# A change to a kernel

A Trainium2 kernel in raw Bass. Each change is traced through the code before it is run; then its result is given, and at the end why.

## The inputs

From the reference program:

~~~python
D_MODEL = 1024
BATCH = 1
SEQ = 512
DEPTH = 2
GRID_W = 64
CTX_LEN = 256
D_MIX = D_MODEL
D_RWKV = D_MIX // 4
RWKV_HEAD_DIM = 64
RWKV_HEADS = D_RWKV // RWKV_HEAD_DIM
DECAY_LORA = 64
ICL_LORA = 64
D_CONV = D_MIX // 4
CONV_WIDTH = 3
D_ATTN = D_MIX // 2
DIFF_HEAD_DIM = 64
DIFF_V_DIM = 2 * DIFF_HEAD_DIM
DIFF_HEADS = D_ATTN // DIFF_V_DIM
Q_BLOCK = 128
ROPE_THETA = 10000.0
ROPE_AXIS_DIM = DIFF_HEAD_DIM // 2
NORM_EPS = 1e-6
RWKV_GN_EPS = 64e-5
IN_SPLITS = (D_RWKV, D_RWKV, D_RWKV, DECAY_LORA, DECAY_LORA, ICL_LORA, ICL_LORA, D_RWKV,
             D_CONV, D_CONV, D_CONV, D_CONV,
             D_ATTN, D_ATTN, D_ATTN, D_ATTN)
D_IN = 4 * D_RWKV + 2 * DECAY_LORA + 2 * ICL_LORA + 4 * D_CONV + 4 * D_ATTN
CHUNK = 64
N_LEFT_CHUNKS = 8
BAND = (N_LEFT_CHUNKS + 1) * CHUNK
HEAD_DIM = 64
N_HEADS_A = 8
N_HEADS_B = 8
A_W = N_HEADS_A * HEAD_DIM
B_W = N_HEADS_B * HEAD_DIM
MIX_W = A_W + B_W
REL_CLIP = 256
LRU_WIDTH = D_MODEL
LRU_BLOCKS = 4
CONV_WIDTH_2 = 4
def setup_inputs(seed=0):
    out = dict(first_inputs(seed))
    for name, value in second_inputs(seed + 1).items():
        if name != "x":
            out[name + "_2"] = value
    return out
def setup_inputs(seed=0):
    import zlib
    import numpy as np
    out = dict(_drawn_inputs(seed))
    spreads = {}
    factors = {'rwkv_w_up': 5.761,
     'rwkv_ln_g': 3.906,
     'rwkv_ln_b': 30.235,
     'diff_subln_g': 2.734,
     'rg_b_a_2': 58.555,
     'rg_b_i_2': 27.394}
    for name, (base, spread) in spreads.items():
        noise = np.random.default_rng([zlib.crc32(name.encode()), seed]).standard_normal(out[name].shape)
        drawn = base * np.exp(spread * noise) if base else spread * noise
        out[name] = __import__('jax').numpy.asarray(drawn.astype(out[name].dtype))
    for name, factor in factors.items():
        out[name] = (out[name] * factor).astype(out[name].dtype)
    return out
~~~

## The kernel

This version passes the check below. Parts that the changes do not touch are left out, as marked.

~~~python
import itertools
import math
from contextlib import ExitStack
import numpy as np
import concourse.bass as bass
from concourse import mybir
ALU = mybir.AluOpType
ACT = mybir.ActivationFunctionType
AXX = mybir.AxisListType.X
F32 = mybir.dt.float32
F32R = mybir.dt.float32r
P = 128
D = 1024
NB = D // P
SEQ, CTX = 512, 256
TOK = SEQ + CTX
NT = TOK // P
DEPTH = 2
# ... lines 19 to 25 left out
C_CONV = 1280
# ... lines 27 to 32 left out
    at, out = start, {}
# ... lines 34 to 39 left out
def constant_columns():
    cols, parts = {}, []
    def put(name, a):
        cols[name] = (sum(p.shape[1] for p in parts), a.shape[1])
        parts.append(a.astype(np.float32))
# ... lines 45 to 52 left out
    for d in range(2):
        before = t[:, None] < s[None, :] if d == 0 else t[:, None] > s[None, :]
        put(f"seen{d}", np.concatenate([before, before | (t[:, None] == s[None, :])], 1))
    lev = []
    for j in range(6):
        for d in range(2):
            r, c = t[:, None] >> j, s[None, :] >> j
            same = (r >> 1) == (c >> 1)
            lev.append(same & ((r & 1) == 1) & ((c & 1) == 0) if d == 0 else same & ((r & 1) == 0) & ((c & 1) == 1))
# ... lines 62 to 74 left out
def build_program(nc, t, out):
    with ExitStack() as ctx:
# ... lines 77 to 86 left out
        hhi = place("hhi", [P, NB, TOK], F32R)
        hlo = place("hlo", [P, NB, TOK], F32R)
# ... lines 89 to 122 left out
        def S(name):
            if name not in sems:
                sems[name] = ctx.enter_context(nc.semaphore(name))
            return sems[name]
        totals = {}
        class Signal:
            def __init__(self, name, total):
                self.sem, self.base = S(name), totals.get(name, 0)
                totals[name] = self.base + total
            def at(self, n):
                return self.base + n
        SEGS = {TOK: [(0, 512), (512, TOK)], SEQ: [(0, 512)]}
        stages = []
        def add_stage(name, body, iters, ntok, rhs, outs):
            st = dict(name=name, body=body, iters=iters, ntok=ntok, rhs=rhs, outs=outs, U=len(body), no=len(outs))
            if stages:
                l = stages[-1]
                st["g0"], st["o0"] = l["g0"] + l["U"] * l["iters"], l["o0"] + l["no"] * l["iters"]
                l["next"] = body[0]
            else:
                st["g0"], st["o0"] = 0, 0
            st["next"] = None
            assert st["U"] % 2 == 0 and st["no"] % 2 == 0
            stages.append(st)
# ... lines 147 to 151 left out
        def turns(st):
            n, lo = st["iters"], 1 if st["g0"] == 0 or "ready" in st or "ramp" in st or "first" in st or "late" in st or "begun" in st else 0
# ... lines 154 to 168 left out
        def sp_stage(sp, st):
            def do(i, last):
                for u, (v, k0, kb, c0, cstep, o, first, fin) in enumerate(st["body"]):
                    g = i * st["U"] + (st["g0"] + u)
                    wait_pos(sp, S("w_split"), g - 1)
                    sp.dma_start(wraw[:, u % 2, 0:kb, :], v[:, k0:k0 + kb, bass.ds(i * cstep + c0, P)]) \
                        .then_inc(S(f"w_landed{u % 2}"), 16)
            run_turns(sp, st, do)
# ... lines 177 to 192 left out
        def split_and_evac(eng, which, part, st):
            def do(i, last):
                for u, desc in enumerate(st["body"]):
                    nxt = st["body"][(u + 1) % st["U"]]
                    if u == st["U"] - 1 and last:
                        nxt = st["next"]
                    if nxt is not None and not ("begun" in st and isinstance(i, int) and i == 0 and u == 0) and not ("ramp" in st and isinstance(i, int) and i == 0 and (u == 0 or "spare" in st)):
# ... lines 200 to 203 left out
                    if desc[7] and st["outs"][o][0] == which:
# ... lines 205 to 207 left out
                        if "begun" in st and isinstance(i, int) and i == 0:
# ... lines 209 to 216 left out
        def pe_ramp(pe, st, ramp, accs, rhs, n):
            pe.wait_ge(S("w_split"), st["g0"] + 2)
            for k in range(8):
                if k == 7:
                    ramp.pe_sum(pe, 7)
                pe.wait_ge(*ramp.ready(k))
# ... lines 223 to 232 left out
        def pe_stage(pe, st):
            def do(i, last):
# ... lines 235 to 238 left out
                for u, (v, k0, kb, c0, cstep, o, first, fin) in enumerate(st["body"]):
                    if "first" in st and isinstance(i, int) and i == 0 and u == 0:
                        st["first"](pe, st)
                        continue
                    if "begun" in st and isinstance(i, int) and i == 0:
                        st["begun"](pe, st, u)
# ... lines 245 to 249 left out
                    if first and not spare:
                        wait_pos(pe, S(f"evac_done{o % 2}"), i * (st["no"] // 2) + (st["o0"] // 2 + o // 2))
                    rhi, rlo = st["rhs"]
                    for s0, s1 in SEGS[st["ntok"]]:
                        acc = PW[o % 2][:, s0 + SEQ:s1 + SEQ] if spare else PW[o % 2][:, s0:s1]
                        for k in range(kb):
                            if "late" in st and isinstance(i, int) and i == 0 and (u, k) in st["late"]:
                                pe.wait_ge(*st["late"][u, k])
                            if "ready" in st and isinstance(i, int) and i == 0 and u == 0 and s0 == 0:
                                pe.wait_ge(*st["ready"](k))
                            a, b = first and k == 0, fin and k == kb - 1
                            pe.matmul(acc, wh[:, k, :], rhi[:, k0 + k, s0:s1], start=a, stop=False)
                            pe.matmul(acc, wl[:, k, :], rhi[:, k0 + k, s0:s1], start=False, stop=False)
                            last_mm = pe.matmul(acc, wh[:, k, :], rlo[:, k0 + k, s0:s1], start=False, stop=b)
                    last_mm.then_inc(S("w_used"), 1)
            run_turns(pe, st, do)
# ... lines 266 to 272 stand in the diff
                self.st = add_stage(name, self.body, 1, 0, rhs, [])
                self.segs = []
                for i, u in enumerate(units):
# ... lines 276 to 281 stand in the diff
                self.where = {(s[0], s[1]): i for i, s in enumerate(self.segs)}
            def chunks(self, u):
                return sum(u_["kb"] if s1 - s0 > 256 else u_["kb"] // 2 for u_ in [self.units[u]]
                           for s0, s1 in u_["segs"])
            def ks(self, i):
                u, j, s0, s1, last = self.segs[i]
                kb = self.units[u]["kb"]
                return [(k,) for k in range(kb)] if s1 - s0 > 256 else [(k, k + 1) for k in range(0, kb, 2)]
            def bank_of(self, i):
# ... lines 291 to 296 stand in the diff
                                                           else i // 2)),)
            def pe_ramp(self, e):
                rhi, rlo = self.rhs
                e.wait_ge(S("w_split"), self.st["g0"] + 2)
                for k in range(8):
                    e.wait_ge(*self.ready(k))
                    for i, (u, j, s0, s1, last) in enumerate(self.segs[:self.ramp]):
# ... lines 304 to 309 left out
                        elif k == 7:
                            ins.then_inc(self.full.sem, 1)
                    yield
                for _ in range(self.chunks(0) + self.chunks(1) - 8):
                    yield
            def evacuated(self, u, j=0):
                i = self.where[u, j]
                return self.free[i % 2].sem, self.free[i % 2].at(i // 2 + 1)
            def sp(self, sp):
                sp_stage(sp, self.st)
            def pe(self, e):
                rhi, rlo = self.rhs
                g0 = self.st["g0"]
                if self.ready:
                    yield from self.pe_ramp(e)
                for i, (u, j, s0, s1, last) in enumerate(self.segs):
                    if i < self.ramp:
                        continue
                    k0, kb = self.units[u]["k0"], self.units[u]["kb"]
                    acc = bank(i % 2)[:, 0:s1 - s0]
                    if j == 0:
                        e.wait_ge(S("w_split"), g0 + u + 1)
                    for wait in self.freed(i):
                        e.wait_ge(*wait)
                    for ks in self.ks(i):
                        for k in ks:
                            e.matmul(acc, whi[:, u % 2, k, :], rhi[:, k0 + k, s0:s1], start=k == 0, stop=False)
                            e.matmul(acc, wlo[:, u % 2, k, :], rhi[:, k0 + k, s0:s1], start=False, stop=False)
                            ins = e.matmul(acc, whi[:, u % 2, k, :], rlo[:, k0 + k, s0:s1], start=False, stop=k == kb - 1)
                        if ks[-1] == kb - 1:
                            if last:
                                ins.then_inc(S("w_used"), 1)
                            else:
                                ins.then_inc(self.full.sem, 1)
                        yield
            def after(self, u):
                if u + 1 < len(self.body):
                    return self.body[u + 1]
                return self.st["next"] if self.split_next else None
            def evac(self, a, i):
                u, j, s0, s1, last = self.segs[i]
                if last:
                    a.wait_ge(S("w_used"), self.st["g0"] + u + 1)
                else:
                    a.wait_ge(self.full.sem, self.full.at(self.full_before[i] + 1))
                self.units[u]["evac"](a, s0, s1, bank(self.bank_of(i))[:, 0:s1 - s0]).then_inc(self.free[i % 2].sem, 1)
            def act(self, a):
                for i, (u, j, s0, s1, last) in enumerate(self.segs):
                    for c in range(len(self.ks(i))):
                        if c == 0 and i:
                            self.evac(a, i - 1)
                        if c == 1 and j == 0 and not (self.ready and u == 0):
# ... lines 362 to 365 left out
                self.evac(a, len(self.segs) - 1)
                yield
            def dve(self, v):
                for i, (u, j, s0, s1, last) in enumerate(self.segs):
                    for c in range(len(self.ks(i))):
                        if c == 2 and j == 0 and not (self.ready and u == 0):
# ... lines 372 to 378 left out
        phases = []
        def phase(name, **engines):
            phases.append(engines)
# ... lines 382 to 418 left out
        def sp_rows(sp):
            def rows(i, at, ap, n):
                sp.dma_start(VR[at:at + n, i, :], ap).then_inc(S("vec_rows"), 16)
# ... lines 422 to 446 left out
            for l in range(DEPTH):
                sp.dma_start(lamb[:, l, :], t["diff_lambda"][l].rearrange("a b -> (a b)").unsqueeze(0)
                              .to_broadcast([P, 256])).then_inc(S("lam_rows"), 16)
        N_ROWS = 16 * (12 * DEPTH + 9)
        def sp_inputs(sp):
            for dst, src in ((const[:, 0:NEARLY], t["const"][:, 0:NEARLY]),
                             (crow[0:8, :], t["c"][0].rearrange("(k p) -> k p", p=P)),
                             (crow[8:16, :], t["c_ctx"].rearrange("(k p) -> k p", p=P))):
                sp.dma_start(dst, src).then_inc(S("first_inputs"), 16)
            for T in range(NT):
                src = t["x"][0, T * P:(T + 1) * P, :] if T < 4 else t["ctx"][0, (T - 4) * P:(T - 3) * P, :]
                sp.dma_start(xtok[:, T, :], src).then_inc(S(f"x_landed{T}"), 16)
            sp_rows(sp)
# ... lines 460 to 540 left out
        def dve_inputs(dve):
# ... lines 542 to 576 left out
            def low(b):
                dve.wait_ge(rooted.sem, rooted.at(b + 1))
                dve.tensor_tensor(hlo[:, b, :], htmp[:, b % 2, :], hhi[:, b, :].bitcast(F32), ALU.subtract) \
                   .then_inc(low_done.sem, 1)
            for b in range(NB):
                if b % 4 == 0:
                    dve_first_scales(dve, b // 4)
                for s, (s0, s1) in enumerate(SEGS[TOK]):
# ... lines 585 to 627 left out
        def act_inputs(act):
# ... lines 629 to 654 left out
            def rounded(b):
                act.wait_ge(S("h_scaled"), b + 1)
                act.activation(hhi[:, b, :], htmp[:, b % 2, :], ACT.Copy).then_inc(rooted.sem, 1)
# ... lines 658 to 676 left out
        def stream_phase(*sts, before=(), pe=None, dve=None, act=None):
            for what in ("ready", "first", "begun"):
                if before and what in before[-1]:
                    sts[0][what] = before[-1][what]
            def engine(which, stage, after):
                def run(e):
                    for part in before:
                        if which in part:
                            part[which](e)
                    for st in sts:
                        stage(e, st)
                    if after:
                        after(e)
                return run
            more = {"pool": lambda pool: [part["pool"](pool) for part in before if "pool" in part]} \
                if any("pool" in part for part in before) else {}
            phase(sts[0]["name"], sp=engine("sp", sp_stage, None), **more, pe=engine("pe", pe_stage, pe),
                  act=engine("act", lambda e, st: split_and_evac(e, "act", hi_part, st), act),
                  dve=engine("dve", lambda e, st: split_and_evac(e, "dve", lo_part, st), dve))
# ... lines 696 to 734 left out
        def post_norm(name, m, last, ntok, gcol):
            segs = SEGS[ntok]
# ... lines 737 to 742 left out
            def pe(e):
                for s0, s1 in segs:
                    ins = e.matmul(PW[2][:, s0:s1], ones, last[:, s0:s1], start=False, stop=True)
                ins.then_inc(summed.sem, 1)
                spin(e, 7, 24)
# ... lines 748 to 761 left out
        def pre_norm(name, ntok, gcol, shift, xnew=None, into=None):
            segs = SEGS[ntok]
            to_hi, to_lo = into or (hhi, hlo)
            ns = len(segs)
# ... lines 766 to 785 left out
            def pe(e):
                for b in range(NB):
                    e.wait_ge(made.sem, made.at(b + 1))
                    for s0, s1 in segs:
                        ins = e.matmul(PW[3][:, s0:s1], ones, sq[:, b % 2, s0:s1], start=b == 0, stop=b == NB - 1)
                    ins.then_inc(summed.sem, 1)
                spin(e, 5, 20)
# ... lines 793 to 810 left out
            return dict(pe=pe, act=act, dve=dve, ready=lambda k: (low_done.sem, low_done.at(k + 1)))
        class Ramp:
            def __init__(self, name, m, last, gpost, gpre, into):
                self.m, self.last, self.gpost, self.gpre, self.into = m, last, gpost, gpre, into
                spare = lambda j: xT[:, 2 * j:2 * j + 2, SEQ:TOK]
                self.root1, self.rstd, self.work = spare(0), spare(1), spare(2)
                self.sq = arena(f"sq_{name}", [P, 4, SEQ], off=57 * K1)
                self.tmp = arena(f"branch_{name}", [P, 2, SEQ], off=65 * K1)
                (self.summed1, self.rooted1, self.xnew, self.squared, self.summed,
                 self.rounded, self.low, self.rooted) = (Signal(n_, c) for n_, c in (
                     ("post_summed", 1), ("post_rooted", 1), ("post_x", NB), ("pre_squares", NB),
                     ("pre_summed", NB), ("pre_rounded", NB), ("pre_low", NB), ("pre_rooted", 1)))
            def ready(self, k):
# ... lines 824 to 826 left out
            def pe(self, e):
                e.matmul(PW[2][:, 0:SEQ], ones, self.last[:, 0:SEQ], start=False, stop=True).then_inc(self.summed1.sem, 1)
                spin(e, 7, 24)
# ... lines 830 to 873 left out
        def split_mix(ntok):
            hr, low_done = Signal("mix_rounded", NB), Signal("mix_low", NB)
            def act(a):
                for b in range(NB):
                    a.activation(hhi[:, b, 0:ntok], mix[:, b, 0:ntok], ACT.Copy).then_inc(hr.sem, 1)
# ... lines 879 to 883 left out
            return dict(act=act, dve=dve, ready=lambda k: (low_done.sem, low_done.at(k + 1)))
        def conv_mixer(l, full, before, late=None):
# ... lines 886 to 892 left out
            units = [dict(w=kview(t["w_in"][l]), k0=0, kb=8, col=C_CONV + P * j, segs=SEGS[n],
                          evac=put(j, ACT.Silu if j >= 6 else ACT.Copy)) for hp in range(2) for j in (2 + hp, 4 + hp, hp, 6 + hp)]
            dense = Dense(f"conv{l}", units, (hhi, hlo), ready=before[-1]["ready"])
            def evacuated(v, i):
                for j in range(len(units[i]["segs"])):
                    v.wait_ge(*dense.evacuated(i, j))
# ... lines 899 to 921 left out
            for i in range(8):
                for c in range(dense.chunks(i)):
                    order.append(("unit", i))
                    if i in (2, 6) and c == 3:
                        order.append(("conv", i // 4))
                    if i == 4 and c == 3:
                        order.append(("gated", 0))
                    if late and i and c == 2:
                        order.append(("turned", MFIRST + i - 1))
                    if late and c == 10:
                        order.append(("rows", MFIRST + i))
                    if late and i == 1 and c == 3:
                        order.append(("lambdas", 0))
            order.append(("unit", 8))
            if late:
                order.append(("turned", MFIRST + 7))
            order.append(("gated", 1))
            def pe_program(e):
                for part in before:
                    part["pe"](e)
                units_ = dense.pe(e)
                for name, i in order:
                    if name == "unit":
                        next(units_, None)
# ... lines 946 to 949 left out
            def act_program(a):
                for part in before:
                    part["act"](a)
                    if part is before[0] and not late:
                        hi_part(a, 0, dense.st, 1, dense.body[1])
                units_ = dense.act(a)
                for name, i in order:
                    if name == "unit":
                        next(units_, None)
                    elif name == "rows":
                        act_mod_rows(a, i)
            def dve_program(v):
                if not late:
                    lo_part(v, 0, dense.st, 1, dense.body[1])
                for part in before:
                    part["dve"](v)
                units_ = dense.dve(v)
                for name, i in order:
                    if name == "unit":
                        next(units_, None)
                    elif name == "conv":
                        dve_conv(v, i)
                    elif name == "gated":
# ... lines 973 to 978 left out
            def sp_program(sp):
                for part in before:
                    if "sp" in part:
                        part["sp"](sp)
                dense.sp(sp)
            phase(f"conv{l}", sp=sp_program, pe=pe_program, act=act_program, dve=dve_program,
                  **({"pool": pool_inputs} if late else {}))
        def attention(l, full):
            n = TOK if full else SEQ
            w = kview(t["w_in"][l])
            q, k, vch, vtok = (arena(f"a{n_}{l}", [P, 2, TOK], off=6 * j * K1) for j, n_ in enumerate("qkvt"))
# ... lines 990 to 998 left out
            HS = 6 if full else 4
            steps = [(h, qt) for h in range(4) for qt in range(HS)]
            ns = len(steps)
# ... lines 1002 to 1011 left out
            nf = 4 * (2 if full else 1)
            ns2 = 2 * ns - (8 if full else 0)
            sc_, mx, ex, cb_, tr, at, vt, vk, pv, osq, osum, ort, omix, roped = (
                Signal(f"attn_{nm}", c) for nm, c in (
                    ("scores", 2 * ns), ("max", 2 * ns), ("exps", 2 * ns), ("combined", ns), ("turned", ns2),
                    ("AT", ns2), ("vturn", 8), ("vtok", 8), ("out", nf), ("out_read", nf), ("sums", nf), ("root", nf),
                    ("normed", nf), ("roped", 8)))
            units = []
            for h in range(4):
                for j, (dest, c0, m) in enumerate(((q, C_AQ, n), (k, C_AK, TOK), (vch, C_AV, TOK))):
                    ev = ringed(dest, h, *((sc_, 2 * HS * (h - 1)), (sc_, 2 * HS * (h - 1)), (vt, 2 * (h - 1)))[j])
                    units.append(dict(w=w, k0=0, kb=8, col=c0 + P * h, segs=SEGS[m], evac=ev))
            for h in range(4):
                units.append(dict(w=w, k0=0, kb=8, col=C_AZ + P * h, segs=SEGS[n], evac=put(z, h)))
            dense = Dense(f"attn{l}", units, (hhi, hlo))
            def evacuated(e, u):
                for j in range(len(units[u]["segs"])):
                    e.wait_ge(*dense.evacuated(u, j))
            def final_of(h, is_ctx):
                return 2 * h + is_ctx if full else h
            def turns_before(i):
                return sum(1 if steps[x][1] >= 4 else 2 for x in range(i))
# ... lines 1034 to 1156 left out
            def dve_rope(v, h, which):
                x = (q, k)[which][:, h % 2, 0:SEQ]
                v.wait_ge(*dense.evacuated(3 * h + which))
# ... lines 1160 to 1166 left out
            def after_slot(s):
                h, x = s // HS, s % HS
                if full:
# ... lines 1170 to 1173 left out
            def real(job):
                return 0 <= job[1] < 4
            per_slot = [0] * (ns + 4)
            at_chunk = {}
            done = sum(dense.chunks(u) for u in range(3))
            lead = done
            for h in range(4):
                nxt = range(3 * (h + 1), 3 * (h + 2)) if h < 3 else range(12, 16)
                total = sum(dense.chunks(u) for u in nxt)
# ... lines 1183 to 1185 left out
            for u in range(12):
                if u % 3 < 2:
                    at_chunk[c + 9 if u else 9] = ("rope", u // 3, u % 3)
                c += dense.chunks(u)
            order, c = [], 0
            def chunks(m):
                nonlocal c
                for _ in range(m):
                    order.append(("unit", c, 0))
                    if c in at_chunk:
                        order.append(at_chunk[c])
                    c += 1
            chunks(lead - 3)
            order.append(("scores", 0, 0))
# ... lines 1200 to 1218 stand in the diff
                        if 1 <= i <= ns:
                            pe_turn(e, i - 1, name == "second")
                    elif name == "values":
                        pe_values(e, i, x)
# ... lines 1223 to 1226 left out
            def act_program(a):
                a.preload_act_table_set("natural_log_exp_and_others")
                units_ = dense.act(a)
                for name, i, x in order:
                    if name == "unit":
                        next(units_, None)
                    elif name == "first":
                        if 1 <= i <= ns:
                            act_at(a, i - 1, 0)
                        if i < ns:
                            act_exps(a, i)
                    elif name == "second":
                        if 1 <= i <= ns:
# ... lines 1240 to 1246 left out
            def dve_program(v):
                units_ = dense.dve(v)
                for name, i, x in order:
                    if name == "unit":
                        next(units_, None)
                    elif name == "rope":
                        dve_rope(v, i, x)
                    elif name == "scores":
                        dve_max(v, i)
                    elif name == "first":
                        if i < ns:
# ... lines 1258 to 1264 stand in the diff
                    evacuated(a, 12 + h)
                    a.activation(z[:, h, 0:n], z[:, h, 0:n], ACT.Silu).then_inc(silu.sem, 1)
            def dve_gate(v):
                for h in range(4):
# ... lines 1269 to 1275 stand in the diff
            col = lambda name, i: VC[:, l, LROW[name] + i:LROW[name] + i + 1]
            r = arena(f"r{l}", [P, 2, TOK])
            k = arena(f"k{l}", [P, 2, TOK], off=6 * K1)
            v_ = arena(f"v{l}", [P, 2, TOK], off=12 * K1)
# ... lines 1280 to 1314 left out
            def put(dest, o, func=ACT.Copy):
                def ev(a, s0, s1, acc):
                    if dest is lora and o == 0 and s0 == 0:
                        a.wait_ge(*gates["done"])
                    return a.activation(dest[:, o, s0:s1], acc, func)
                return ev
# ... lines 1321 to 1327 stand in the diff
            def pe_up(e, kind, hp):
                if kind == 0 and hp == 0:
                    e.wait_ge(s_wup.sem, s_wup.at(32))
                if hp == 0:
                    evacuated(e, kind)
# ... lines 1333 to 1433 left out
            pe_jobs = {(1, 3): [(pe_up, 0, 0)], (1, 10): [(pe_up, 0, 1)], (2, 4): [(pe_up, 1, 0)], (2, 11): [(pe_up, 1, 1)],
# ... lines 1435 to 1437 left out
                       (9, dense.chunks(9) - 1): [(lambda e: pe_scores(e, 0, 0),)]}
            act_jobs = {(1, 6): [(act_sigmoids, 0, 0)], (2, 1): [(act_sigmoids, 0, 1)], (2, 7): [(act_sigmoids, 1, 0)],
                        (3, 2): [(act_sigmoids, 1, 1)], (5, 8): [(act_root,)], (9, 0): [(lambda a: act_first_decays(a),)]}
            dve_jobs = {(0, 0): [(dve_first,)], (1, 8): [(dve_scan_decays, 0)], (2, 6): [(dve_scan_decays, 1)],
                        (4, 3): [(dve_squares,)], (4, 10): [(dve_bound, 0)], (5, 5): [(dve_bound, 1)], (5, 11): [(dve_kk,)],
                        (6, 3): [(dve_vtok, 0), (dve_vtok, 1)], (6, 5): [(dve_vtok, 2)], (6, 6): [(dve_vtok, 3)],
# ... lines 1444 to 1463 stand in the diff
                keys_and_queries(pool, 0, 0)
                arena2_free(pool)
            def arena2_free(e):
                e.wait_ge(S("w_used"), dense.st["g0"] + len(stream_units))
# ... lines 1468 to 1476 left out
            def has_y(j):
                return full or j >= 2
# ... lines 1479 to 1482 left out
            mb, mk, unit, xt, ab_out, kw_out = (count(n_, m_) for n_, m_ in (
                ("mb", 2), ("mk", 2), ("unit", 1), ("xt", 1), ("ab_out", 2), ("kw_out", 2)))
            T_made, T_out, X_made, X_out = (count(n_, m_) for n_, m_ in (("T", 12), ("T_out", 12), ("X", 10), ("X_out", 10)))
            xa, xa_out, gq, G_out = (count(n_, m_) for n_, m_ in (("xa", 1), ("xa_out", 2), ("gq", 1), ("G_out", 1)))
            first_y = 0 if full else 2
# ... lines 1488 to 1522 left out
            def pe_p1(e, j, lv, d):
                if lv == 0:
                    wait(e, unit, 1, j, 1)
# ... lines 1526 to 1691 left out
            def act_first_decays(a):
                a.wait_ge(S("w_used"), dense.st["g0"] + len(stream_units) - 1)
# ... lines 1694 to 1762 left out
            def dve_unit(v, j):
                v.drain()
                L = MB[j % 2][:, :, 0, :]
                v.tensor_tensor(L, L, ident2.unsqueeze(1).to_broadcast([P, 8, CH]), ALU.add).then_inc(unit.sem, 1)
# ... lines 1767 to 1822 left out
            def slot(s):
# ... lines 1824 to 1831 left out
                for name, j, lv, d in (
# ... lines 1833 to 1839 left out
                        ("decayed", b, 1, 0), ("ab", a, 0, 0), ("p1", s, 5, 0), ("p1", s, 5, 1), ("unit", a, 0, 0),
# ... lines 1841 to 1852 left out
            program = [("Lk", 0, 0, 0), ("mask_b", 0, 0, 0), ("mask_b", 0, 1, 0), ("unit", 0, 0, 0), ("decays", 1, 0, 0),
# ... lines 1854 to 1873 left out
            def act_scan(a):
                arena2_free(a)
                a.preload_act_table_set("natural_log_exp_and_others")
                for name, j, lv, d in program:
# ... lines 1878 to 1893 left out
                    elif name == "w0":
                        if has_y(0):
                            wait(a, QT_out, 1, 0, 1)
                        hi_part(a, 0, dense.st, len(stream_units), dense.st["next"])
                    elif name == "high":
                        act_high(a, j)
            def dve_scan(v):
# ... lines 1901 to 1903 left out
                for name, j, lv, d in program:
# ... lines 1905 to 1912 left out
                    elif name == "unit":
# ... lines 1914 to 1922 left out
                    elif name == "w0":
                        lo_part(v, 0, dense.st, len(stream_units), dense.st["next"])
# ... lines 1925 to 1938 left out
            groups = [P, SEQ, None] if full else [P, None]
            NG = len(groups)
            sum_bank = [4, 5, 6] if full else [4, 6]
# ... lines 1942 to 2004 left out
            def act_high(a, b):
                if b == 7:
                    wait(a, QT_out, 1, LAST - first_y, 1)
                a.activation(hhi[:, b, 0:n], mix[:, b, 0:n], ACT.Copy).then_inc(rounded.sem, 1)
            def act_high_y(a, g):
                a.wait_ge(y_done.sem, y_done.at(g + 1))
                a.activation(of(hhi[:, 0:2, :], g), of(y, g), ACT.Copy).then_inc(rounded.sem, 1)
# ... lines 2012 to 2032 left out
            def dve_low(v, b):
                v.wait_ge(rounded.sem, rounded.at(b - 1))
                v.tensor_tensor(hlo[:, b, 0:n], mix[:, b, 0:n], hhi[:, b, 0:n].bitcast(F32), ALU.subtract).then_inc(low_done.sem, 1)
            def dve_low_y(v, g):
                v.wait_ge(rounded.sem, rounded.at(7 + g))
                v.tensor_tensor(of(hlo[:, 0:2, :], g), of(y, g), of(hhi[:, 0:2, :].bitcast(F32), g), ALU.subtract) \
# ... lines 2039 to 2078 left out
                    dve_read_y(v, g)
                for g in range(NG):
                    dve_low_y(v, g)
            def pool_program(g):
# ... lines 2083 to 2089 stand in the diff
                act_scan(a)
                act_tail(a)
            def dve_program(v):
                engine(v, dense.dve(v), dve_jobs, gates["dve"])
                dve_scan(v)
                dve_tail(v)
            part = dict(sp=dense.sp, pe=pe_program, act=act_program, dve=dve_program, pool=pool_program, first=pe_tail)
            return part
        phase_of = {}
        before = []
        in_arena = lambda name, shape, off: arena(name, shape, off=48 * K1 + off)
        for l in range(DEPTH):
            full = l < DEPTH - 1
            n = TOK if full else SEQ
            v = lambda kind, l=l: (lambda b, s: scl[:, 3 * l + kind, 2 * b + s:2 * b + s + 1])
            if l == 0:
                conv_mixer(l, full, [dict(sp=sp_inputs, pe=pe_inputs, act=act_inputs, dve=dve_inputs, ready=first_ready)],
# ... lines 2107 to 2119 stand in the diff
        def attn2(m, last, gpost):
            TR, STEPS, HALF = 8, 32, 3
            w = kview(t["attn_w_in_2"][0])
            h2 = (arena2("h2hi", [P, NB, SEQ], F32R), arena2("h2lo", [P, NB, SEQ], F32R, off=16 * K1))
            bias = arena2("bias2", [P, 8, SEQ], off=32 * K1)
            mhi = place("mix2hi", [P, NB, SEQ], F32R, at=at_mix)
            mlo = place("mix2lo", [P, NB, SEQ], F32R, at=at_mix + 16 * K1)
            q, k, vch, vtok = (arena(f"{n_}2", [P, 2, SEQ], off=(8 + 4 * j) * K1) for j, n_ in enumerate("qkvt"))
# ... lines 2128 to 2140 left out
            for tr in range(TR):
                for j in range(3):
                    o = 3 * tr + j
                    col = (1536 if tr % 2 == 0 else 0) + 512 * j + P * (tr // 2)
                    body.append((w, 0, 8, col, 0, o, True, True))
# ... lines 2146 to 2151 left out
                    outs.append(("dve", ev))
# ... lines 2153 to 2155 left out
            st["spare"] = [place(f"spare2_{x}", [P, 8, P], F32R, at=at_mix + 4 * K1 * i) for i, x in enumerate(("hi", "lo"))]
# ... lines 2157 to 2160 left out
            def pe_units(e):
                for half, _ in enumerate(pe_ramp(e, st, ramp, (bank(0), bank(1)), h2, SEQ)):
# ... lines 2163 to 2165 left out
                for u, (v, k0, kb, c0, cstep, o, first, fin) in enumerate(body):
# ... lines 2167 to 2181 left out
            def act_units(a):
                for u in range(nu):
                    for kk in range(8):
                        if kk == 1 and u >= 2:
                            hi_part(a, 0, st, u + 1, body[u + 1] if u + 1 < nu else st["next"])
                        yield
            def dve_units(v):
# ... lines 2189 to 2191 left out
                for u in range(nu):
                    for kk in range(8):
                        if kk == 0 and u:
                            evac(u - 1)
                        if kk == 2 and u >= 2:
                            lo_part(v, 0, st, u + 1, body[u + 1] if u + 1 < nu else st["next"])
# ... lines 2198 to 2337 left out
            def logs_before(i):
                return sum(kind(x) == "B" for x in range(i))
# ... lines 2340 to 2398 left out
            order = [("unit", 0)] * (24 - HALF) + [("slot", -1, 1)] + [("unit", 0)] * HALF
            for s in range(STEPS + 3):
                for half in range(2):
                    order.append(("slot", s, half))
                    if s < STEPS - 4:
                        order += [("unit", 0)] * HALF
                    elif s == STEPS - 4 and half == 0:
                        order.append(("unit", 0))
                    elif s == STEPS - 4:
                        order.append(("second", 0))
                    elif s < STEPS + 2:
                        n = 2 * (s - STEPS + 3) + half
                        if n < 7:
                            order.append(("begin", 0, n))
                        if 1 <= n < 8:
                            order.append(("begin", 1, n - 1))
            order += [("begin", 1, tr) for tr in range(TR - 1) if ("begin", 1, tr) not in order]
            order += [("begin", 0, tr) for tr in range(TR - 1) if ("begin", 0, tr) not in order]
            def merged(units, slot, second=None, begin=None):
# ... lines 2418 to 2431 left out
            def pe_program(e):
                ramp.pe(e)
                merged(pe_units, pe_slot, begin=pe_begin)(e)
            def act_program(a):
                ramp.act(a, st)
                merged(act_units, act_slot, split_second(hi_part))(a)
            def dve_program(v):
                ramp.dve(v, st)
                merged(dve_units, dve_slot, split_second(lo_part))(v)
            def sp_units(sp):
                for u, (v, k0, kb, c0, cstep, o, first, fin) in enumerate(body):
                    if u == 2:
                        sp.wait_ge(S("phase_end"), 3 * phase_of["attn2"])
                        sp.wait_ge(S("bias_stored"), 16)
                        src = bass.AP(fwdd.tensor, fwdd.offset, [[1, P], [LR, 8], [1, SEQ]])
                        sp.dma_start(bias[:, :, :], src).then_inc(S("bias_tile"), 16)
                    sp.wait_ge(S("w_split"), g0 + u - 1)
                    sp.dma_start(wraw[:, u % 2, 0:kb, :], v[:, k0:k0 + kb, c0:c0 + P]).then_inc(S(f"w_landed{u % 2}"), 16)
# ... lines 2450 to 2454 left out
        def ffn(l, m, last, gpost):
# ... lines 2456 to 2487 left out
            def pe_program(e):
                ramp.pe(e)
                pe_stage(e, st_gu)
            def act_program(a):
                ramp.act(a, st_gu)
                split_and_evac(a, "act", hi_part, st_gu)
            def dve_program(v):
# ... lines 2495 to 2508 left out
        def recurrent(m, last, gpost):
# ... lines 2510 to 2628 left out
            def gated(e, b):
# ... lines 2630 to 2660 left out
            def pe_program(e):
                ramp.pe(e)
                dense = pe_units(e)
# ... lines 2664 to 2668 left out
            def act_program(a):
                ramp.act(a, st)
                dense = act_units(a)
# ... lines 2672 to 2684 left out
            def dve_program(v):
                ramp.dve(v, st)
                dense = dve_units(v)
# ... lines 2688 to 2703 left out
            def pool_program(pool):
                pool.wait_ge(S("phase_end"), 3 * phase_of["rg"])
# ... lines 2706 to 2714 left out
        st, last, zero = squares_beside("b20", m0, in_arena, lambda ev: plain("wout2", t["attn_w_out_2"][0], 0, 8, SEQ,
                                                                               mixed, ev))
        stream_phase(st, before=[attn_part, dict(zero, begun=attn_begun)])
# ... lines 2718 to 2720 left out
        st, last, zero = squares_beside("b21", m1, in_arena, lambda ev: plain("wout3", t["rg_w_out_2"][0], 0, 8, SEQ,
                                                                               mixed, ev))
        stream_phase(st, before=[rg_part, dict(zero, ready=rg_ready)])
# ... lines 2724 to 2762 left out
        def sp_out(sp):
            done = [(T, 0, o_rows, T + 1) for T in range(4)] + [(0, 512, o_rows, 5), (1, 512, o_rows2, 1), (2, 512, o_rows, 6),
                                                              (3, 512, o_rows2, 2)]
            for T, c, sig, count in done:
                sp.wait_ge(sig.sem, sig.at(count))
                sp.dma_start(out[0, T * P:(T + 1) * P, c:c + 512], otok[:, T, c:c + 512]).then_inc(S("out_stored"), 16)
            sp.wait_ge(S("out_stored"), 128)
        phase("output", sp=sp_out, pe=pe_out, act=act_out, dve=dve_out)
        def run(eng, which):
            for i, ph in enumerate(phases):
                if which in ph:
                    ph[which](eng)
                eng.drain().then_inc(S("phase_end"), 1)
                eng.wait_ge(S("phase_end"), 3 * (i + 1))
# ... lines 2777 to 2817 left out
~~~

## The check

Each version is built for the chip and then run in the instruction-level simulator with its race detector on. The run must end, and the outputs must be finite and agree with the reference within bounds. A version can fail by a data race, a semaphore race, a deadlock, NaN or inf, wrong values, a read of memory that it has not written, or a refusal by the build. The simulator fills memory that was never written with NaN and refuses most reads of bytes that still belong to an earlier tile. The race detector takes semaphore waits and drains, with what follows from them, as order. Queue order serves between TensorE's matmuls and transposes, except in the row-tile case below; on another engine it does not order a compute instruction's write after an earlier compute instruction's read, whatever the distance. It also counts as data races, when nothing orders them, two engines on one PSUM bank and 32-partition quadrant, reads included; two matmuls from different row tiles of one tiling mode into one bank and quadrant; and two Pool instructions in which different Q7 cores both read or both write the same 16 partitions, the cores being counted from each operand's start partition. A wait on an engine's compute instruction covers its earlier compute instructions. Most reads of SBUF or PSUM bytes last written under another tensor's name are refused, padding included.

## Change 1, to the kernel above

~~~diff
--- before.py
+++ after.py
@@ -266,7 +266,7 @@
             if "after_pe" in st:
                 st["after_pe"](pe)
         class Dense:
-            def __init__(self, name, units, rhs, ready=None, split_next=True):
+            def __init__(self, name, units, rhs, ready=None, split_next=True, banks_of=None):
                 self.units, self.rhs, self.ready, self.split_next = units, rhs, ready, split_next
                 self.ramp = sum(len(u["segs"]) for u in units[:2]) if ready else 0
                 self.body = [(u["w"], u["k0"], u["kb"], u["col"], 0, i, True, True) for i, u in enumerate(units)]
@@ -276,6 +276,8 @@
                     for j, (s0, s1) in enumerate(u["segs"]):
                         self.segs.append((i, j, s0, s1, j == len(u["segs"]) - 1))
                 n = len(self.segs)
+                self.taken = [(f.sem, f.at((len(banks_of.segs) + 1 - b) // 2)) for b, f in enumerate(banks_of.free)] \
+                    if banks_of else []
                 self.full = Signal("seg_full", sum(not s[4] for s in self.segs))
                 self.free = [Signal(f"seg_free{b}", (n + 1 - b) // 2) for b in range(2)]
                 self.full_before = [sum(not s[4] for s in self.segs[:i]) for i in range(n)]
@@ -291,6 +293,8 @@
                 return i if i < self.ramp else i % 2
             def freed(self, i):
                 b = i % 2
+                if i < 2 and self.taken:
+                    return (self.taken[b],)
                 if i < self.ramp or i < 2:
                     return ()
                 return ((self.free[b].sem, self.free[b].at(max(i // 2 - 1, 1) if i < self.ramp + 2 and self.ramp > 2
@@ -1200,19 +1204,26 @@
             chunks(3)
             for s in range(ns + 4):
                 order.append(("first", s, 0))
+                if s == ns:
+                    order.append(("unit", c, 0))
+                order += [("stream", 0, 0)] * 2 if s == ns else []
                 order += [job for job in after_slot(s) if real(job)][:1]
                 chunks(per_slot[s] // 2)
                 order.append(("second", s, 0))
+                order += [("stream", 0, 0)] * 2 if ns <= s < ns + 2 else []
                 if s + 1 < ns:
                     order.append(("scores", s + 1, 0))
                 order += [job for job in after_slot(s) if real(job)][1:]
                 chunks(per_slot[s] - per_slot[s] // 2)
-            order.append(("unit", c, 0))
+            stream_begun = {}
             def pe_program(e):
                 units_ = dense.pe(e)
+                stream_begun["units"] = stream_begun["dense"].pe(e)
                 for name, i, x in order:
                     if name == "unit":
                         next(units_, None)
+                    elif name == "stream":
+                        next(stream_begun["units"])
                     elif name == "scores":
                         pe_scores(e, i)
                     elif name in ("first", "second"):
@@ -1258,7 +1269,7 @@
                             dve_combine(v, i)
                     elif name == "sums":
                         dve_normed(v, i, x)
-            phase("attention", sp=dense.sp, pe=pe_program, act=act_program, dve=dve_program)
+            attn_part = dict(sp=dense.sp, pe=pe_program, act=act_program, dve=dve_program)
             silu, gated = Signal("attn_silu", 4), Signal("attn_gated", 1)
             def act_gate(a):
                 for h in range(4):
@@ -1269,7 +1280,8 @@
                     v.wait_ge(silu.sem, silu.at(h + 1))
                     v.tensor_tensor(mix[:, 4 + h, 0:n], mix[:, 4 + h, 0:n], z[:, h, 0:n], ALU.mult)
                 v.drain().then_inc(gated.sem, 1)
-            return dict(act=act_gate, dve=dve_gate, done=(gated.sem, gated.at(1)))
+            stream_begun["chunks"] = sum(job[0] == "stream" for job in order)
+            return attn_part, dict(act=act_gate, dve=dve_gate, done=(gated.sem, gated.at(1)), dense=dense, begun=stream_begun)
         def rwkv(l, full, gates):
             n = TOK if full else SEQ
             w_in = t["w_in"][l]
@@ -1321,7 +1333,8 @@
             stream_units = [dict(w=w_in_k, k0=0, kb=8, col=c0 + P * o, segs=SEGS[m], evac=put(dest, o, func if o == 0 or dest is z else ACT.Copy))
                      for dest, c0, m, func in ((lora, C_LORA, TOK, ACT.Tanh), (k, C_K, TOK, ACT.Copy), (v_, C_V, TOK, ACT.Copy),
                                                (r, C_R, n, ACT.Copy), (z, C_Z, n, ACT.Silu)) for o in range(2)]
-            dense = Dense(f"rwkv{l}", stream_units, (hhi, hlo), split_next=False)
+            dense = Dense(f"rwkv{l}", stream_units, (hhi, hlo), split_next=False, banks_of=gates["dense"])
+            gates["begun"]["dense"] = dense
             def evacuated(e, u):
                 for j in range(len(stream_units[u]["segs"])):
                     e.wait_ge(*dense.evacuated(u, j))
@@ -1444,20 +1457,20 @@
                         (6, 7): [(dve_vtok, 4), (dve_vtok, 5), (dve_keys, 0)], (7, 3): [(dve_keys, 1)],
                         (7, 5): [(dve_rated, 0)], (7, 7): [(dve_rated, 1)], (8, 3): [(dve_bonus,)],
                         (9, 3): [(lambda v: keys_and_queries(v, 0, 1),)], (9, 6): [(dve_bonus_v,)]}
-            def engine(e, units_, jobs, first=None):
+            def engine(e, units_, jobs, first=None, begun=0):
                 if first:
                     first(e)
                 for u in range(len(stream_units)):
                     for c in range(dense.chunks(u)):
-                        next(units_, None)
+                        if u or c >= begun:
+                            next(units_, None)
                         for what, *args in jobs.get((u, c), ()):
                             what(e, *args)
                 next(units_, None)
             def pool_weights(pool):
-                pool.wait_ge(S("phase_end"), 3 * phase_of[f"rwkv{l}"])
+                pool.wait_ge(*gates["done"])
                 pool.dma_start(wup[:, 0, :], t["rwkv_w_up"][l].rearrange("d a n -> (d a) n")).then_inc(s_wup.sem, 16)
                 pool.dma_start(wup[:, 1, :], t["rwkv_a_up"][l].rearrange("d a n -> (d a) n")).then_inc(s_wup.sem, 16)
-            phase_of[f"rwkv{l}"] = len(phases)
             def pool_stream(pool):
                 pool_weights(pool)
                 pool.wait_ge(s_bonus.sem, s_bonus.at(1))
@@ -2083,7 +2096,7 @@
                 pool_stream(g)
                 pool_scan(g)
             def pe_program(e):
-                engine(e, dense.pe(e), pe_jobs)
+                engine(e, gates["begun"]["units"], pe_jobs, begun=gates["begun"]["chunks"])
                 pe_scan(e)
             def act_program(a):
                 engine(a, dense.act(a), act_jobs, gates["act"])
@@ -2107,13 +2120,13 @@
                            late=True)
             else:
                 conv_mixer(l, full, before + [pre_norm(f"{l}", TOK, v(0), v(1), before[0]["xnew"])])
-            gates = attention(l, full)
+            attn_part, gates = attention(l, full)
             rwkv_part = rwkv(l, full, gates)
             m = arena(f"m{l}", [P, NB, TOK], off=24 * K1)
             st, last, zero = squares_beside(f"{l}", m, in_arena,
                                              lambda ev: plain(f"wout{l}", t["w_out"][l], 0, 8, n, (hhi, hlo), ev))
             rwkv_part["zero"] = zero["dve"]
-            stream_phase(st, before=[rwkv_part])
+            stream_phase(st, before=[attn_part, rwkv_part])
             if full:
                 before = [post_norm(f"{l}", m, last, n, v(2))]
         b2 = lambda name, base=0: (lambda b: VC[:, 2, B2ROW[name] + base + b:B2ROW[name] + base + b + 1])
~~~

### Trace

1. The hunks in order.
 - `Dense.__init__`: new argument `banks_of`.
 - `taken`: the two full counts of the earlier Dense's `seg_free0` and `seg_free1`.
 - `freed`: segments 0 and 1 wait on `taken`.
 - Attention `order`: the closing `("unit", c, 0)` moves to slot `s == ns`, and six `("stream", 0, 0)` entries are added. PE runs them from the rwkv generator, writing bank 0 and reading `whi`, `wlo`, `hhi` and `hlo`.
 - `phase("attention", ...)` becomes the dict `attn_part`, so its drain and `phase_end` barrier go.
 - The return now carries `dense` and `begun`.
 - rwkv's Dense gets `banks_of`.
 - `engine` gains `begun`, and `pool_weights` waits on `gates["done"]` instead of `phase_end`.
 - `phase_of[f"rwkv{l}"]` is removed.
 - rwkv's PE uses the started generator, and `stream_phase` takes `[attn_part, rwkv_part]`.

2. Is `taken` the right count? With `full`, attention has 16 units of two segments, 32 in all, so `(32 + 1 - b) // 2` is 16 for each bank. Without it, q and z have one segment while k and v have two: 4*5 + 4 = 24, giving 12 and 12. `self.free` is sized `(n + 1 - b) // 2`, the same numbers, and `f.at` adds the base. rwkv has `ready=None`, so `ramp` is 0 and segments 0 and 1 use banks 0 and 1. The count closes.

3. How many chunks run early? `if s == ns` gives two, and `ns <= s < ns + 2` gives two each for two slots, so six. rwkv unit 0 is `lora` with `SEGS[TOK]`: eight chunks for columns 0 to 512, then four for 512 to 768. All six lie in segment 0, on bank 0. `engine` skips `c < 6` only at u = 0, so the generator resumes at c = 6. The `seg_full` increment comes with k = 7, the eighth chunk. No chunk is lost or repeated.

4. Can PE block for ever at the first stream chunk? It waits for `w_split` at `g0 + 1`. Attention's Dense keeps `split_next=True`, and `after(15)` returns `st["next"]`, rwkv's first body entry, split at c = 1 and c = 2 of unit 15. SP is ordered by `wait_pos(sp, S("w_split"), g - 1)`, with both `sp` parts run in turn. The wait on `taken[0]` is met by the evacuation of segment 30 (or 22), issued at c = 0 of the last segment. Neither waits on a stream chunk. The lines filling `per_slot` are left out; that all chunks are placed before slot ns cannot be confirmed. The moved final `unit` keeps the total of `next` calls, and no cycle is visible.

5. Does bank 0 clash with attention? Dense already owns banks 0 and 1 while scores and values run, and `taken[0]` orders the new write after ACT's read. The bank choices of scores and values are left out. The last evacuation reads bank 1 while stream writes bank 0; the Trainium skill's PSUM page confines collisions to one bank and quadrant. This closes as far as printed.

6. Do rwkv's SBUF writes overtake attention's readers? `r`, `k` and `v_` at arena offsets 0, 6 and 12 K1 lie on attention's q, k and v rings. The first rwkv evacuation is to `lora`, and `put` makes ACT wait on `gates["done"]`. That comes from `v.drain().then_inc(gated.sem, 1)` after DVE waited for `silu` 4, which covers ACT's earlier instructions. Later evacuations follow on ACT. `pe_up` at (1, 3) waits for the evacuation of unit 0, so it follows the gate. Pool waits for the same count, and `dve_first` comes after the drain. These uses close behind the gate.

7. What orders the gate itself? The removed barrier was `eng.drain().then_inc(S("phase_end"), 1)` with `eng.wait_ge(S("phase_end"), 3 * (i + 1))`, formerly between attention's last DVE work and `dve_gate`. `engine` calls `first(e)` at once, so `dve_gate` now directly follows attention's loop, whose last branch is `dve_normed(v, i, x)`. Its body is left out. Its place and its signal ("normed", `nf`) point to it as the writer of the `mix` blocks 4 to 7.

8. `dve_gate` for h = 0 to 3 contains only `v.wait_ge(silu.sem, silu.at(h + 1))` and a `tensor_tensor` reading and rewriting `mix[:, 4 + h, 0:n]`. Does `silu` stand for the normed write? `act_gate` waits only `evacuated(a, 12 + h)`, ACT's own evacuations of `z`, and then activates `z`. ACT's last attention work supplies inputs to normalisation, so it precedes the last normed write. No printed wait consumes the last `omix` count, and the drain in `dve_gate` stands after the multiplies.

9. Does DVE queue order suffice? The Trainium skill's vector page says the pipeline flush does not make a same-engine read after write safe. The kernel treats it so: `dve_unit` begins with `v.drain()`, and ACT waits on its own evacuation before the in-place Silu. For h = 3 the write of `mix[:, 7]` is among attention's last DVE jobs, and the gate reads and overwrites those bytes with no printed order. Heads 0 to 2 may be covered by later waits in omitted code; the last head has no later job to cover it.

10. Remaining places. `stream` falls through the visible ACT and DVE branches. `stream_begun["dense"]` is set in `rwkv` before engine programs run. `before[-1]` is still `rwkv_part`, which holds `first`. No printed line reads `phase_of["rwkv..."]`, and the other entries are taken from `len(phases)`.

11. Weighing. Counts, banks and rwkv's buffer reuse close. The gate multiply lost the barrier that ordered DVE's normalised `mix` before DVE's in-place read and write. A trailing drain inside the omitted `dve_normed` would close it, but none is printed. The forecast is a data race on `mix`, most plainly block 7, at the first attention-to-rwkv crossing.

Verdict before the run: it fails with a data race (chance of passing: 36 in 100).

### Result

The version failed with a data race.

~~~text
RaceCondition: Single-core race (core 0)
READ(mix_60) without proper synchronization with prior op WRITE(mix_60) which is DVE instruction #386, but this READ is only synchronized with DVE instructions through #385.
Prior Instruction I-19300 : DVE TensorScalarPtr wait:S[attn_root]>=8 out=[dt.float32@mix_60_set+5888:[[6144, 128], [1, 256]]] in=[dt.float32@aosb0_91_set:[[1536, 128], [1, 256]], dt.float32@scl_57_set+112:[[128, 128], [1, 1]], dt.float32@aosb0_91_set+1024:[[1536, 128], [1, 256]]] op0=AluOpType.mult reverse0=False op1=AluOpType.mult reverse1=False apply_transpose=False is_tensor_scalar_addr=False is_scalar_tensor_tensor=True is_tensor_tensor_scan=False negate_second_output=False  update:S[attn_normed]++1
Current Instruction I-19308 : DVE TensorTensor wait:S[attn_silu]>=4 out=[dt.float32@mix_60_set+5376:[[6144, 128], [1, 768]]] in=[dt.float32@mix_60_set+5376:[[6144, 128], [1, 768]], dt.float32@az0_86_set+2304:[[3072, 128], [1, 768]]] op=AluOpType.mult 
~~~

## Trying a fix

Step 9 found this: DVE #386, the `attn_normed` write at `mix_60_set+5888` (block 7, columns 512 to 767), precedes the gate's read from 5376 (7*768), synchronized only through #385. A drain opening `dve_gate` supplies the missing order for every head; `silu` cannot.

~~~diff
--- before.py
+++ after.py
@@ -1277,4 +1277,5 @@
                     a.activation(z[:, h, 0:n], z[:, h, 0:n], ACT.Silu).then_inc(silu.sem, 1)
             def dve_gate(v):
+                v.drain()
                 for h in range(4):
                     v.wait_ge(silu.sem, silu.at(h + 1))
~~~

The drain completes every earlier DVE write to `mix` before the first gate multiply, replacing the order of the removed phase barrier. It changes no semaphore count and waits only for DVE's own issued work, so it adds no cycle. The risk is a second crossing that this race hid, likely in left-out arena or PSUM users on PE, ACT or Pool; the printed ones stand behind `gates["done"]`. A pass is likely. Chance of passing: 84 in 100.

The patched version passed the check.

The pass confirms that the drain supplies the missing order, and it cures the fault; the patched version was not run on a chip. It gives up any overlap of the first three multiplies with the last normalised write, and keeps the rest of the change. The forecast says of the printed crossings that they "stand behind `gates["done"]`". That is false for the early stream chunks, which wait on `w_split` and `taken[0]`. No other printed place needs mending.

## Why change 1 failed

The rule is that a VectorE read of bytes that an earlier VectorE instruction wrote needs more than queue order, as the check applies it and as the Trainium skill's vector page states. Before the change, the phase's drain and barrier supplied it. That page measured stale reads between two consecutive DVE operations and says that one intervening operation removed them. Three multiplies stand between this pair, so whether a chip would return stale data is unclear.

The trace in hindsight. The forecast was right. Steps 7 to 9 decided it: the lost boundary, the `silu` wait that does not cover the write, and DVE queue order. Step 7 inferred from left-out lines that `dve_normed` writes `mix`, and step 11 allowed for a hidden drain in it; the message shows such a write with no cover at the gate. The chunk-placement doubt in step 4 and the bank doubt in step 5 are settled for the simulator by the patched version, which differs from the failing one only by the drain.

To carry over. When a phase boundary with a drain is removed, check each engine's reads and writes in the later part against the accesses to the same bytes in the earlier part, the engine's own included, and wherever one of the two is a write, find a drain or semaphore wait that covers the earlier one. Between TensorE's matmuls and transposes queue order serves, except for two from different row tiles of one tiling mode into one bank and quadrant. The read that raced here was the fourth multiply of the gate, not the first, so looking only at the first access is not enough.
